# A change to a kernel

A Trainium2 kernel in raw Bass. Each change is traced through the code before it is run; then its result is given, and at the end why.

## The inputs

From the reference program:

~~~python
D_MODEL = 1024
BATCH = 1
SEQ = 256
DEPTH = 1
MEM_LEN = 256
DA_HEADS = 8
DA_HEAD_DIM = 64
DA_QK = DA_HEADS * 2 * DA_HEAD_DIM
DA_V = DA_HEADS * 2 * DA_HEAD_DIM
Q_BLOCK = 128
SSD_EXPAND = 2
SSD_INNER = SSD_EXPAND * D_MODEL
SSD_HEAD_DIM = 64
SSD_HEADS = SSD_INNER // SSD_HEAD_DIM
SSD_GROUPS = 4
SSD_HEADS_PER_GROUP = SSD_HEADS // SSD_GROUPS
SSD_STATE = 128
SSD_CONV = 4
SSD_CHUNK = 128
SSD_CONV_DIM = SSD_INNER + 2 * SSD_GROUPS * SSD_STATE
XA_HEADS = 4
XA_HEAD_DIM = D_MODEL // XA_HEADS
D_FF = 2816
N_BRANCH = 2
IN_SIZES = (DA_QK, DA_QK, DA_V, SSD_INNER, SSD_CONV_DIM, SSD_HEADS, N_BRANCH * D_MODEL)
IN_WIDTH = DA_QK + DA_QK + DA_V + SSD_INNER + SSD_CONV_DIM + SSD_HEADS + N_BRANCH * D_MODEL
NORM_EPS = 1e-6
SUBLN_EPS = 1e-5
HY_WIDTH = 512
HY_ORDER = 2
SHORT_CONV = 3
FILTER_EMB = 33
FILTER_HIDDEN = 64
DECAY_TARGET = 1e-2
FAST_DECAY = 0.3
SLOW_DECAY = 1.5
MIN_DECAY = math.log(DECAY_TARGET) / SLOW_DECAY
MLA_HEADS = 8
QK_NOPE = 64
V_DIM = 64
def setup_inputs(seed=0):
    out = dict(first_inputs(seed))
    for name, value in second_inputs(seed + 1).items():
        if name != "x":
            out[name + "_2"] = value
    return out
def setup_inputs(seed=0):
    import zlib
    import numpy as np
    out = dict(_drawn_inputs(seed))
    spreads = {}
    factors = {'ffn1_pre_g': 3.074,
     'ffn1_post_g': 4.753,
     'mix_post_g': 4.131,
     'b_gate': 8.0,
     'da_lambda_q1': 8.0,
     'da_subln_g': 6.563,
     'ssd_conv_b': 4.035,
     'ssd_norm_g': 5.479,
     'xa_pre_g': 4.973,
     'xa_post_g': 4.904,
     'mem_norm_g': 3.29,
     'ffn2_pre_g': 7.162,
     'ffn2_post_g': 8.0,
     'g_norm_2': 8.0,
     'b_gate_2': 21.402,
     'b_short_2': 8.0,
     'b_f1_2': 8.0,
     'freq_1_2': 8.0,
     'b_f2_2': 8.0,
     'freq_2_2': 8.0,
     'hy_bias_2': 5.097,
     'g_cq_2': 64.0,
     'w_uq_2': 3.772,
     'g_ckv_2': 64.0,
     'g_qn_2': 64.0,
     'g_kn_2': 64.0}
    for name, (base, spread) in spreads.items():
        noise = np.random.default_rng([zlib.crc32(name.encode()), seed]).standard_normal(out[name].shape)
        drawn = base * np.exp(spread * noise) if base else spread * noise
        out[name] = __import__('jax').numpy.asarray(drawn.astype(out[name].dtype))
    for name, factor in factors.items():
        out[name] = (out[name] * factor).astype(out[name].dtype)
    return out
~~~

## The kernel

This version passes the check below. Parts that the changes do not touch are left out, as marked.

~~~python
import math
from contextlib import ExitStack
import numpy as np
import concourse.bass as bass
from concourse import mybir
F32 = mybir.dt.float32
F32R = mybir.dt.float32r
I32 = mybir.dt.int32
ALU = mybir.AluOpType
ACT = mybir.ActivationFunctionType
AX = mybir.AxisListType
P = 128
SEQ = 256
# ... lines 14 to 25 left out
SSD_CONV = 4
# ... lines 27 to 30 left out
HY = 512
HY_TILES = HY // P
FILTER_EMB = 33
FILTER_HIDDEN = 64
# ... lines 35 to 40 left out
TURN_MID = float(np.float32(round((2 * math.pi - TURN_HI) * 2 ** 20) / 2 ** 20))
# ... lines 42 to 54 left out
    def add(stage, w, cols, kt=KD, row=0):
# ... lines 56 to 62 left out
    def plain(stage, w, at, n, width=256, kt=KD):
# ... lines 64 to 142 left out
MIXED = [slice(0, 2), slice(2, 4), slice(4, 6), slice(6, 7), slice(7, 8)]
Y_TURNS = [4, 5, 6, 7, 0, 1, 2, 3]
POST = ["ffn1_post_g", "mix_post_g", "xa_post_g", "ffn2_post_g"]
def shape_constants():
    i = np.arange(P)
    upper = (i[:, None] <= i[None, :]).astype(np.float32)
    strict = (i[:, None] > i[None, :]).astype(np.float32)
    causal = np.where(strict.T > 0, np.float32(-1e30), np.float32(0))
    mask = np.concatenate([causal, np.zeros((P, P), np.float32), causal], axis=1)
    square = np.concatenate([np.eye(P, dtype=np.float32), upper, strict, mask], axis=1)
    w = 2 * np.pi * (np.arange(SEQ) + 0.5) / (2 * SEQ)
    s = np.arange(SEQ)
    def tiles(m):
        return np.ascontiguousarray(m.reshape(-1, P, m.shape[1]).transpose(1, 0, 2).astype(np.float32))
    even, odd = s[0::2], s[1::2]
    low = w[0:P]
    ahead = np.concatenate([np.cos(even[:, None] * low), np.cos(odd[:, None] * low),
                            -np.sin(even[:, None] * low), -np.sin(odd[:, None] * low)], axis=1)
    back = np.concatenate([np.cos(low[:, None] * even), np.cos(low[:, None] * odd),
                           -np.sin(low[:, None] * even), -np.sin(low[:, None] * odd)], axis=1) / SEQ
    fold = ahead.copy()
    fold[0, 2 * P:3 * P] = -np.sin(SEQ * low)
    dft = np.concatenate([ahead, fold, back], axis=1).astype(np.float32)
    t = np.linspace(0.0, 1.0, SEQ, dtype=np.float32)[:, None]
    bands = (FILTER_EMB - 1) // 2
    f = np.linspace(1e-4, bands - 1, bands, dtype=np.float32)
    ang = np.float32(2.0 * np.pi / SEQ) * np.arange(SEQ, dtype=np.float32)[:, None] * f[None, :]
    emb = np.concatenate([t, np.cos(ang), -np.sin(ang)], axis=-1).astype(np.float32)
    deltas = np.abs(np.linspace(math.log(1e-2) / 1.5, math.log(1e-2) / 0.3, HY, dtype=np.float32))
    order = np.concatenate([s[-1:], odd, even])
    decay = np.exp(-t * deltas).astype(np.float32)
    decay = np.concatenate([decay[order[at:at + P]] for at in FOLD_AT], axis=1)
    inv = np.float32(10000.0) ** (-np.arange(0, QK_ROPE, 2, dtype=np.float32) / np.float32(QK_ROPE))
    rot = s.astype(np.float32)[:, None] * inv[None, :]
    rope = tiles(np.concatenate([np.cos(rot), np.sin(rot)], axis=1))
    return {"c_square": square, "c_dft": dft, "c_emb": np.ascontiguousarray(emb[order].T), "c_decay": decay, "c_rope": rope}
def program(nc, a, out):
    with ExitStack() as ctx:
        def sb(name, shape, dt=F32, scope=ctx):
            return scope.enter_context(nc.sbuf_tensor("sb_" + name, shape, dt))
        sems = {}
        def S(name):
            if name not in sems:
                sems[name] = ctx.enter_context(nc.semaphore("s_" + name))
            return sems[name]
        strict_r = sb("strict_r", [P, P], F32R)
        rstd = sb("rstd", [P, 16])
# ... lines 190 to 196 stand in the diff
        post_sum = sb("post_sum", [P, TOK])
        ssd_ssq = sb("ssd_ssq", [P, TOK, SSD_GROUPS])
        w_raw = [sb(f"w_raw{i}", [P, BLOCK]) for i in range(RING)]
        w_hi = [sb(f"w_hi{i}", [P, BLOCK], F32R) for i in range(STAGES)]
        w_lo = [sb(f"w_lo{i}", [P, BLOCK], F32R) for i in range(STAGES)]
        x = sb("x", [P, TOK, D])
        newton = sb("newton", [P, 3, 16])
        hT_hi = sb("hT_hi", [P, KD, SEQ], F32R)
        hT_lo = sb("hT_lo", [P, KD, SEQ], F32R)
        square = sb("square", [P, 6 * P])
        ident, upper, strict, causal = square[:, 0:P], square[:, P:2 * P], square[:, 2 * P:3 * P], square[:, 3 * P:]
        cols = sb("cols", [P, NCOLS])
        rows = sb("rows", [P, NROWS])
        c_ssq = sb("c_ssq", [P, 2, TOK])
        post_eps = sb("post_eps", [P, TOK])
# ... lines 212 to 218 left out
        def place(at, name, shape, dt=F32):
            with ExitStack() as here:
                places[0] += 1
                if at:
                    sb(f"before{places[0]}", [P, int(at * 256)], F32, here)
                return sb(name, shape, dt, here)
# ... lines 225 to 297 left out
        xa_q = place(16, "xa_q", [P, KD, SEQ])
        xa_xn = place(24, "xa_xn", [P, TOK, D])
        xa_p = place(24, "xa_p", [P, 2, 2, SEQ])
        xa_PT = place(28, "xa_PT", [P, 2, SEQ])
        xa_st = place(30, "xa_st", [P, 2, 4, 2])
        xa_hi = place(32, "xa_hi", [P, KD, SEQ], F32R)
        xa_lo = place(40, "xa_lo", [P, KD, SEQ], F32R)
        post_tmp = place(56, "post_tmp", [P, 512])
        mg_T = mg[:].rearrange("p k t -> p (k t)").rearrange("p (t d) -> p t d", t=TOK)
# ... lines 307 to 317 stand in the diff
                [place(64, "half10", [P, 2, HY]), place(100, "half11", [P, 2, HY])]]
        spec = place(84, "spec", [P, 2, 4, HY])
        gate2 = place(0, "gate2", [P, 16, SEQ])
        z_hy = place(16, "z_hy", [P, HY_TILES, SEQ])
        z_at = place(20, "z_at", [P, HY_TILES, SEQ])
        sec_xn = place(24, "sec_xn", [P, TOK, D])
        sec_hi = place(8, "sec_hi", [P, KD, SEQ], F32R)
        sec_lo = place(48, "sec_lo", [P, KD, SEQ], F32R)
        mv = place(24, "mv", [P, TOK, MLA_HEADS, V_DIM])
        dft_b = place(28, "dft_b", [P, 4, P])
        hy_half = place(30, "hy_half", [P, HY])
# ... lines 329 to 336 left out
        uT = place(44, "uT", [P, TOK, HY])
# ... lines 338 to 353 left out
        hy_re = place(32, "hy_re", [P, 2, HY])
        hy_im = place(100, "hy_im", [P, 2, HY])
# ... lines 356 to 374 left out
        def read(ins, key):
            ins.then_inc(bank_read[fills[key][0]], 1)
# ... lines 377 to 380 left out
        def _(pe):
# ... lines 382 to 395 left out
            def ends(ins, key):
                ins.then_inc(bank_full[fills[key][0]], 1)
# ... lines 398 to 413 left out
            def feature_products(o, b, tiles, a_hi, a_lo, kt=KD, width=256, at=0, ready=None, between=None, key=None):
                hi, lo = halves(b, kt, width)
                for i in range(tiles):
                    if between and i == 1:
                        between()
                    c = slice(at + i * P, at + (i + 1) * P)
# ... lines 420 to 428 left out
            def feature_block(key, b, tiles, a_hi, a_lo, kt=KD, width=256, bank=None, at=0, last=True, ready=None, between=None):
# ... lines 430 to 435 left out
                else:
                    ends(mm, key)
            def token_block(key, b, width, a_hi, a_lo, bank=None, ready=None):
                hi, lo = weights(b, KD, width)
                o = claim(key, b % 3 if bank is None else bank, b)
                for t in range(TOK):
                    c = slice(t * P, (t + 1) * P)
# ... lines 443 to 462 left out
            def last_block(key, b, a_hi, a_lo, at=None):
                hi, lo = weights(b, KD, 256)
                for t in range(TOK):
                    o = claim(f"{key}.{t}", at[t] if at else 7 if t else b % 3, b if t else None)
                    c = slice(t * P, (t + 1) * P)
                    for k in range(KD):
                        mm = product(o[:, 0:256], a_hi[:, k, c], a_lo[:, k, c], hi[:, k, :], lo[:, k, :], k == 0, k == KD - 1)
                    if t == 0:
                        ends(mm, f"{key}.{t}")
# ... lines 472 to 477 left out
            def raw_turn(n, landed):
                o = [claim(f"norm{n}.{i}", 3 + i) for i in range(5)]
                for t in range(TOK):
                    for i, group in enumerate(columns_of(n)):
# ... lines 482 to 486 left out
                        if t:
                            ends(mm, f"norm{n}.{i}")
# ... lines 489 to 493 left out
            def root_turn(n):
# ... lines 495 to 500 left out
                ends(mm, f"rb{n}")
            def mem_root_turn():
# ... lines 503 to 506 left out
                ends(mm, "mem_rb")
# ... lines 508 to 510 left out
            def norm_turn(n, src, turns):
                pe.wait_ge(S("xn_ready"), 2 * turns)
                for kp in range(KD // 2):
# ... lines 514 to 518 left out
                    ends(mm, f"norm{n}.{kp}")
# ... lines 520 to 545 left out
            def ffn_part(n, norm):
# ... lines 547 to 559 left out
                def down_block(c, turn=0, parts=(512,), all_three=False):
# ... lines 561 to 563 left out
                    for k in range(2):
                        pe.wait_ge(S("ffn_lo"), FF_TILES * (n - 1) + 2 * c + 1 + k + 2 * turn)
                        for i in range(4):
                            t, h = slice(i // 2 * P, (i // 2 + 1) * P), slice(i % 2 * 512, (i % 2 + 1) * 512)
# ... lines 568 to 570 left out
                            else:
                                for m, (a, w) in enumerate(((f["hi"], hi), (f["hi"], lo), (f["lo"], hi))):
                                    at = 0
                                    for width in parts if all_three or m == 2 else (512,):
                                        cut = slice(i % 2 * 512 + at, i % 2 * 512 + at + width)
                                        mm = pe.matmul(o[i][:, at:at + width], a[:, k, t], w[:, k, cut], start=False, stop=False)
                                        at += width
                            if c == PAIRS - 1 and k == 1 and i < 3:
                                ends(mm, f"down{n}.{i}")
# ... lines 580 to 609 left out
            def dt_turn():
# ... lines 611 to 615 left out
                ends(mm, "dtT")
            xbc, qkv, zb, gb = FIRST["xbc"], FIRST["qkv"], FIRST["z"], FIRST["gate"]
            def xbc_turn(i):
# ... lines 619 to 626 left out
                ends(mm, f"xT{i}")
# ... lines 628 to 633 left out
            def ssd_sums():
# ... lines 635 to 637 left out
                ends(pe.matmul(o[:, SSD_HEADS:2 * SSD_HEADS], strict, ssd_A[:, 0, :], start=True, stop=True), "sums")
                pe.wait_ge(S("strict_r"), 1)
            def ssd_unit(u):
                c, g = divmod(u, SSD_GROUPS)
                o = claim(f"cb{u}", 3)
                ends(pe.matmul(o[:, 0:P], ssd_bF[:, g, c * P:(c + 1) * P], ssd_cF[:, g, c * P:(c + 1) * P],
                               start=True, stop=True), f"cb{u}")
                for q in range(2):
# ... lines 646 to 648 left out
                    ends(pe.matmul(o[:], strict_r[:], ssd_uA_lo[:, q, :], start=False, stop=True), f"seg{u}.{q}")
                if c == 0:
                    pe.wait_ge(S("ssd_xdd"), 1)
                    o = claim(f"state{g}", 6)
                    ends(pe.matmul(o[:], ssd_bT[:, g, :], ssd_xdd[:, g * 512:(g + 1) * 512], start=True, stop=True),
                         f"state{g}")
            def ssd_diag(u):
                c, g = divmod(u, SSD_GROUPS)
# ... lines 657 to 662 left out
                ends(mm, f"diag{u}")
                if c:
                    wait_read(pe, f"state{g}")
                    o = claim(f"yoff{g}", 6)
                    ends(pe.matmul(o[:], ssd_cF[:, g, P:2 * P], ssd_state[:, g, :], start=True, stop=True), f"yoff{g}")
# ... lines 668 to 680 left out
            def da_scores(h):
                for j in range(2):
                    o = claim(f"das{h}.{j}", 3 + j)
                    r = slice(j * DA_DIM, (j + 1) * DA_DIM)
                    pe.matmul(o[:, 0:P], da_q[r, h, 0:P], da_k[r, h, 0:P], start=True, stop=True)
                    mm = pe.matmul(o[:, P:P + SEQ], da_q[r, h, P:SEQ], da_k[r, h, :], start=True, stop=True)
                    ends(mm, f"das{h}.{j}")
            def da_turn(h):
# ... lines 689 to 692 left out
                ends(mm, f"daT{h}")
            def da_out(h):
                wait_read(pe, f"daT{h}")
                o = claim(f"dao{h}", 6)
                e = slice(h * P, (h + 1) * P)
                pe.matmul(o[:, 0:P], da_PT[:, 0:P], da_v[:, 0, e], start=True, stop=True)
                pe.matmul(o[:, P:2 * P], da_PT[:, P:2 * P], da_v[:, 0, e], start=True, stop=False)
                ends(pe.matmul(o[:, P:2 * P], da_PT[:, 2 * P:3 * P], da_v[:, 1, e], start=False, stop=True), f"dao{h}")
            def y_turn(kp):
# ... lines 702 to 706 left out
                ends(mm, f"yT{kp}")
# ... lines 708 to 743 left out
            for i in range(8):
# ... lines 745 to 751 left out
                if i == 6:
                    pe.wait_ge(S("da_on"), 2)
                    for hp in range(4):
                        o = claim(f"oT{hp}", 3 + hp)
                        for j in range(2):
                            for t in range(TOK):
                                mm = turn(o[:, j * SEQ + t * P:j * SEQ + (t + 1) * P], da_o[:, 2 * hp + j, t, :])
                        ends(mm, f"oT{hp}")
            for hp in range(4):
                wait_read(pe, f"oT{hp}")
            def filter_hidden(i):
# ... lines 763 to 772 stand in the diff
                if i == 0:
                    pe.wait_ge(S("hid_sin"), 2)
# ... lines 775 to 782 stand in the diff
                    pe.wait_ge(S("folded"), 6)
                    pe.wait_ge(S("dft_f_in"), 16)
                o = claim(f"spec{n}.{i}", bank)
                src = kfil[:, i, 2 * n * HY:(2 * n + 1) * HY] if i < 2 else kdif[:, i - 2, n, :]
                ends(pe.matmul(o[:], dft_f[:, i, :], src, start=True, stop=True), f"spec{n}.{i}")
            for i in range(4):
                b = FIRST["attn_out"] + i
                if i < 3:
                    feature_block(f"attn{i}", b, 2, o_hi, o_lo)
# ... lines 792 to 813 left out
            def xa_scores(h):
# ... lines 815 to 821 left out
                ends(mm, f"xas{h}")
            def xa_turn(h):
# ... lines 824 to 828 left out
                ends(mm, f"xaT{h}")
            def xa_out(h):
# ... lines 831 to 837 left out
                ends(mm, f"xao{h}")
# ... lines 839 to 877 left out
            for i in range(4):
                feature_block(f"zz{i}", FIRST["z_hy"] + i, 2, hT_hi, hT_lo, ready=None if i else norm_done(6))
                if i == 2:
                    pe.wait_ge(S("c_ready"), 4)
                    for k in range(5):
# ... lines 883 to 887 left out
                        if k % 2 or k == 4:
                            ends(mm, f"cT{k // 2}")
# ... lines 890 to 905 left out
            def hyena_turn(n):
# ... lines 907 to 909 left out
                for e in range(2):
# ... lines 911 to 915 left out
                    ends(mm, f"uT{n}.{e}")
            def hyena_ahead(n, f):
                if n == 0 and f == 0:
                    pe.wait_ge(S("dft_ab_in"), 32)
                for e in range(2):
# ... lines 921 to 924 left out
                    ends(pe.matmul(o[:], dft_a[:, i, :], uT[:, e, :], start=True, stop=True), f"uf{n}.{i}")
            def hyena_back(n):
                for cp in range(2):
# ... lines 928 to 935 left out
                    ends(mm, f"yt{n}.{cp}")
            def head_turn(s):
                pe.wait_ge(S("mla_qk"), s + 1)
                for hp in range(4):
# ... lines 940 to 943 left out
                    ends(mm, f"mT{s}.{hp}")
            def mla_scores(h):
# ... lines 946 to 951 left out
                ends(mm, f"ms{h}")
            def mla_turn(h):
# ... lines 954 to 958 left out
                ends(mm, f"mPT{h}")
            def mla_out(h):
# ... lines 961 to 968 left out
                if h % 2:
                    ends(mm, f"mo{h // 2}")
            def at_turn(c, bank):
# ... lines 972 to 975 left out
                ends(mm, f"aT{c}")
# ... lines 977 to 1030 left out
            for half in range(2):
                hi, lo = weights(FIRST["out"] + half, KD // 2, 512)
                for t in range(TOK):
                    c = slice(t * P, (t + 1) * P)
# ... lines 1035 to 1043 left out
        def _(act):
# ... lines 1045 to 1050 left out
            def round_second(part):
                n = BLOCK // SECOND_PARTS
                c = slice(part * n, (part + 1) * n)
# ... lines 1054 to 1063 left out
            def copy(key, dst, src):
                read(act.activation(dst, src, ACT.Copy), key)
# ... lines 1066 to 1079 left out
            def ffn_part(n):
# ... lines 1081 to 1109 left out
                if n == 1:
                    post_gain(0, POST[0])
# ... lines 1112 to 1127 left out
                def mem_high(side):
                    act.wait_ge(S("mem_n"), 4 * side + 4)
                    k = slice(4 * side, 4 * side + 4)
# ... lines 1131 to 1174 left out
            for side in range(2):
                act.wait_ge(S("x_even"), 2 * side + 2)
                act.wait_ge(S("x_odd"), 2 * side + 2)
                k = slice(4 * side, 4 * side + 4)
# ... lines 1179 to 1188 left out
            act.dma_start(fcols[:], a["fcols"]).then_inc(S("small_in"), 16)
# ... lines 1190 to 1216 left out
            def last_tap(i):
# ... lines 1218 to 1220 left out
                for c in range(2):
                    ch = 2 * i + c
                    act.activation(ssd_conv[:, i % 2, c, :], o[:, c * SEQ:(c + 1) * SEQ], ACT.Identity,
                                   scale=col("ssd_conv_w", SSD_CONV * ch + SSD_CONV - 1),
                                   bias=col("ssd_conv_b", ch)).then_inc(S("conv_tap"), 1)
# ... lines 1226 to 1240 left out
            for i in range(12):
# ... lines 1242 to 1248 left out
                if i == 0:
                    o = full(act, "sums")
                    act.activation(ssd_ecs[:], o[:, 0:SSD_HEADS], ACT.Exp).then_inc(S("ssd_ecs"), 1)
                    read(act.activation(ssd_decay[:], o[:, SSD_HEADS:2 * SSD_HEADS], ACT.Exp), "sums")
                if 1 <= i <= 8:
                    u = i - 1
                    for q in range(2):
# ... lines 1256 to 1258 left out
                        read(act.activation(ssd_L[:, q, :], o[:], ACT.Exp), f"seg{u}.{q}")
# ... lines 1260 to 1262 left out
            post_gain(1, POST[1])
            act.wait_ge(S("lam_dot"), 2)
            act.activation(da_lam[:, 2:4], da_lam[:, 0:2], ACT.Exp).then_inc(S("lam_exp"), 1)
            def da_exps(h):
# ... lines 1267 to 1269 left out
                for j in range(2):
                    for q in range(2):
                        c = slice(0, P) if q == 0 else slice(P, P + SEQ)
                        ins = act.activation(da_p[:, j, c], da_s[:, j, c], ACT.Exp, bias=da_st[:, 1, 2 * j + q:2 * j + q + 1],
# ... lines 1274 to 1295 left out
            def gate_bias(i):
                o = full(act, f"gate{i}")
                for c in range(2):
                    ins = act.activation(mix_gate[:, 2 * i + c, :], o[:, c * SEQ:(c + 1) * SEQ], ACT.Identity,
                                         bias=col("b_gate", 2 * i + c))
                read(ins, f"gate{i}")
# ... lines 1302 to 1338 left out
            for i in range(8):
                after(FIRST["ssd_out"] + i)
                if i in (0, 1):
                    da_exps(i + 6)
                if i in (3, 4):
                    da_rows(i + 3)
                if i in (2, 3):
                    da_columns(i + 4)
                if i == 6:
                    for hp in range(4):
# ... lines 1349 to 1361 stand in the diff
                act.wait_ge(S("mixed"), i + 1)
                act.activation(mixed_hi[:, c, :], mg[:, c, :], ACT.Copy).then_inc(S("mixed_hi"), 1)
                if i == 0:
                    hidden_sin(0)
            after(FIRST["attn_out"] + 3)
            act.activation(late_hi[:], mem_T[:], ACT.Copy).then_inc(S("late_hi"), 1)
            hidden_sin(1)
            act.dma_start(decay[:].rearrange("p w d -> p (w d)"), a["c_decay"]).then_inc(S("decay_in"), 16)
            act.dma_start(bias_row[:], a["hy_bias"].unsqueeze(0)).then_inc(S("bias_in"), 16)
            out_part("mix_out", "mix", 1)
            def taps(i):
                t, c = divmod(i, 4)
                o = full(act, f"taps{i}")
                copy(f"taps{i}", kfil[:, t, c * HY:(c + 1) * HY], o[:])
            def spectrum(i):
                n, f = divmod(i, 4)
# ... lines 1378 to 1384 left out
            post_gain(2, POST[2])
# ... lines 1386 to 1390 left out
            def xa_exps(h):
# ... lines 1392 to 1395 left out
                for q in range(2):
                    ins = act.activation(xa_p[:, h % 2, q, :], o[:, q * SEQ:(q + 1) * SEQ], ACT.Exp, bias=xa_st[:, h % 2, 1, q:q + 1],
                                         scale=xa_r[:, q:q + 1], accum_out=xa_st[:, h % 2, 2, q:q + 1])
                read(ins, f"xas{h}")
# ... lines 1400 to 1424 left out
            for i in range(6):
                taps(i)
# ... lines 1427 to 1429 left out
            for i in range(6, 8):
                taps(i)
            post_gain(3, POST[3])
# ... lines 1433 to 1451 left out
            read(token_scale(cq[:, :, 0:256], two(o)), "cq0")
            after(FIRST["cq"])
            o = full(act, "ckv")
            read(token_scale(ckv, two(o)), "ckv")
# ... lines 1456 to 1460 left out
            read(token_scale(k_rope, two(o)[:, :, P:P + QK_ROPE]), "cq1")
# ... lines 1462 to 1474 left out
            for i in range(4):
                o = full(act, f"zz{i}")
                read(act.activation((z_hy if i < 2 else z_at)[:, 2 * (i % 2):2 * (i % 2) + 2, :], two(o), ACT.Silu), f"zz{i}")
# ... lines 1478 to 1496 left out
            for t in range(TOK):
                for h in range(0, 1024, 512):
                    o = full(act, f"ukv.{t}.{h}")[:].rearrange("p (h c) -> p h c", h=4)
                    heads = slice(h // P, h // P + 4)
# ... lines 1501 to 1509 left out
            def centre_tap(i):
                o = full(act, f"hy{i}")
                for c in range(2):
                    ch = 2 * i + c
                    act.activation(hyF[:, ch, :], o[:, c * SEQ:(c + 1) * SEQ], ACT.Identity, scale=col("w_short_2", 3 * ch + 1),
                                   bias=col("b_short_2", ch)).then_inc(S("hy_mid"), 1)
# ... lines 1516 to 1534 left out
            def mla_exps(h):
# ... lines 1536 to 1539 left out
                for q in range(2):
                    ins = act.activation(m_p[:, h % 2, q, :], o[:, q * SEQ:(q + 1) * SEQ], ACT.Exp, bias=m_st[:, 1, q:q + 1],
                                         scale=m_rs[:, q * MLA_HEADS + h:q * MLA_HEADS + h + 1],
                                         accum_out=m_sum[:, q, h:h + 1])
                read(ins, f"ms{h}")
            def gate_rows(i):
                o = full(act, f"gg{i}")
                for c in range(2):
                    ins = act.activation(gate2[:, 2 * i + c, :], o[:, c * SEQ:(c + 1) * SEQ], ACT.Identity,
                                         bias=col("b_gate_2", 2 * i + c))
                read(ins, f"gg{i}")
# ... lines 1551 to 1557 left out
            for i in range(MLA_HEADS + 2):
# ... lines 1559 to 1573 left out
                if i >= 8:
                    for j in range(8):
                        wait_read(act, f"gg{j}")
                    c = slice(8 * (i - 8), 8 * (i - 7))
# ... lines 1578 to 1596 left out
        def _(dve):
# ... lines 1598 to 1602 left out
            ts, tt, stt = dve.tensor_scalar, dve.tensor_tensor, dve.scalar_tensor_tensor
# ... lines 1604 to 1609 left out
            def low_second(part):
                n = BLOCK // SECOND_PARTS
                c = slice(part * n, (part + 1) * n)
# ... lines 1613 to 1624 left out
            def inverse_root(dst, sums, n, width, eps, eps_tile=None):
                v, h, q = (newton[:, i, 0:n] for i in range(3))
                if eps_tile is None:
                    link(ts(v, sums, 1.0 / width, eps, ALU.mult, ALU.add))
                else:
                    link(stt(v, sums, 1.0 / width, eps_tile, ALU.mult, ALU.add))
                link(ts(dst.bitcast(I32), v.bitcast(I32), -0.5, float(0x5F3759DF), ALU.mult, ALU.add))
# ... lines 1632 to 1636 left out
                link(ts(q, h, 0.375, 1.25, ALU.mult, ALU.add))
# ... lines 1638 to 1645 left out
            def row_scale(src, dst, root):
                for t in range(TOK):
                    ts(dst[:, t, :], src[:, t, :], root[:, t:t + 1], None, ALU.mult).then_inc(S("xn_ready"), 1)
# ... lines 1649 to 1652 left out
            def ffn_root(n):
                row_root(n, xr[:])
                ts(post_eps[:], newton[:, 0, 0:2], EPS, None, ALU.mult).then_inc(S("root"), 1)
            def norm_low(n, gain, hi, lo):
                for i, group in enumerate(columns_of(n)):
# ... lines 1658 to 1662 left out
                    read(ins, f"norm{n}.{i}")
# ... lines 1664 to 1666 left out
            def fold_decay(t, way, n=slice(0, 2)):
                if way == 0:
                    for i in range(4 * t, 4 * t + 4):
                        wait_read(dve, f"taps{i}")
                    dve.wait_ge(S("decay_in"), 16)
                src = fold_ways(t, n)[way]
                link(tt(src, src, decay[:, FOLD[t][way], :].unsqueeze(1).to_broadcast([P, src.shape[1], HY]), ALU.mult))
            def fold_difference(t, n=slice(0, 2)):
# ... lines 1675 to 1678 left out
                else:
                    link(dif)
                    ts(kdif[0:1, t], behind[0:1], -1.0, None, ALU.mult).then_inc(S("folded"), 2)
# ... lines 1682 to 1695 left out
            def ffn_part(n):
# ... lines 1697 to 1741 left out
                if n == 1:
# ... lines 1743 to 1746 left out
                    def mem_low(side):
                        dve.wait_ge(S("mem_hi"), side + 1)
                        k = slice(4 * side, 4 * side + 4)
# ... lines 1750 to 1759 left out
                else:
                    first, second = slice(0, 1), slice(1, 2)
# ... lines 1762 to 1776 left out
                for i in (1, 0, 3, 2):
                    t, h = i // 2, slice(i % 2 * 512, (i % 2 + 1) * 512)
# ... lines 1779 to 1782 left out
                    read(stt(f["xn"][:, t, h], o[:], 0.5, post_g[:, h], ALU.mult, ALU.mult), key)
# ... lines 1784 to 1786 left out
            def residual(i_post, keys, y, last):
# ... lines 1788 to 1790 left out
                for t, c in ((0, slice(0, D)), (1, slice(0, D // 2)), (1, slice(D // 2, D))):
                    stt(x[:, t, c], y[:, t, c], rstd[:, 2 + t:3 + t], x[:, t, c], ALU.mult, ALU.add).then_inc(S("x_ready"), 1)
                dve.wait_ge(S("x_ready"), X_READY[i_post])
            def out_part(stage, key, i_post):
                dve.wait_ge(S("post_g_in"), 16 * (i_post + 1))
                for i in range(3):
                    dve.wait_ge(S("post_ssq"), POST_SSQ[i_post - 1] + i + 1)
                    o = banks[fills[f"{key}{i}"][0]]
                    c = slice(i * 256, (i + 1) * 256)
                    g = post_g[:, c].unsqueeze(1).to_broadcast([P, TOK, 256])
                    read(tt(mg_T[:, :, c], two(o), g, ALU.mult), f"{key}{i}")
                    low_after(FIRST[stage] + i)
                link(dve.tensor_reduce(post_sum[:], post_ssq[:, :, 0:3], AX.X, ALU.add))
                link(ts(post_sum[:], post_sum[:], 1.0 / D, EPS, ALU.mult, ALU.add))
                c = slice(3 * 256, 4 * 256)
                for t in range(TOK):
                    dve.wait_ge(S("post_ssq"), POST_SSQ[i_post - 1] + 4 + t)
                    o = banks[fills[f"{key}3.{t}"][0]]
                    read(tt(mg_T[:, t, c], o[:, 0:256], post_g[:, c], ALU.mult), f"{key}3.{t}")
# ... lines 1810 to 1814 left out
            for k in range(1, KD, 2):
                dve.wait_ge(S(f"xT_in{k // (KD // FIRST_PARTS)}"), 16)
                ts(hT[:, k, :], hT[:, k, :], first_g[:, k:k + 1], None, ALU.mult).then_inc(S("x_odd"), 1)
            for side in range(2):
                dve.wait_ge(S("x_hi"), side + 1)
                k = slice(4 * side, 4 * side + 4)
# ... lines 1821 to 1832 left out
            def causal_conv(i):
                key, dst, taps = f"xbc{i}", ssd_conv[:, i % 2], SSD_CONV
                dve.wait_ge(S("conv_tap"), 2 * i + 2)
                o = banks[fills[key][0]]
                for c in range(2):
                    ch = 2 * i + c
                    u, v = o[:, c * SEQ:(c + 1) * SEQ], dst[:, c, :]
                    for j in range(1, taps):
                        ins = stt(v[:, j:SEQ], u[:, 0:SEQ - j], col("ssd_conv_w", taps * ch + taps - 1 - j), v[:, j:SEQ],
                                  ALU.mult, ALU.add)
                        if c == 0 or j < taps - 1:
                            link(ins)
                read(ins, key)
            def time_step(part):
                e, u, ln, c5 = ssd_dtt[:, 2], ssd_dtt[:, 3], ssd_dtt[:, 4], ssd_dtt[:, 5]
                if part == 0:
                    o = full(dve, "dtT")
                    read(tt(ssd_dtt[:, 0].rearrange("p (t h) -> p t h", t=TOK),
# ... lines 1851 to 1853 left out
                    link(ts(ssd_dtt[:, 1], ssd_dtt[:, 0], -1.0, None, ALU.mult))
                    tt(ssd_dtt[:, 1], ssd_dtt[:, 1], ssd_dtt[:, 0], ALU.min).then_inc(S("dt_abs"), 1)
                elif part == 1:
                    dve.wait_ge(S("dt_exp"), 2)
                    ts(u, e, 1.0, None, ALU.add).then_inc(S("dt_one"), 1)
                    dve.wait_ge(S("dt_one"), 1)
                    link(ts(c5, u, -1.0, None, ALU.add))
# ... lines 1861 to 1873 left out
            def ssd_inputs(c, half):
                h, e = slice(half * 16, half * 16 + 16), slice(half * 1024, half * 1024 + 1024)
# ... lines 1876 to 1886 left out
            def ssd_steps(u):
                c, g = divmod(u, SSD_GROUPS)
# ... lines 1889 to 1894 left out
            def ssd_rows(u, between=None):
                c, g = divmod(u, SSD_GROUPS)
# ... lines 1897 to 1902 left out
                read(tt(ys, o[:], ssd_t[:], ALU.add), f"diag{u}")
                wait_read(dve, f"diag{u}")
                if c:
                    o = full(dve, f"yoff{g}")
                    read(tt(th, o[:].rearrange("p (h d) -> p h d", d=64), each(ssd_ecs[:, 8 * g:8 * g + 8], 64), ALU.mult),
# ... lines 1908 to 1919 left out
            for i in range(1, 10):
                if i <= 8:
# ... lines 1922 to 1925 left out
                    read(tt(ssd_cb[:], o[:, 0:P], upper, ALU.mult), f"cb{u}")
# ... lines 1927 to 1943 left out
            ts(sub_g[:], col("da_subln_g"), 1.0 - LAM_INIT, None, ALU.mult).then_inc(S("sub_g"), 1)
            dve.wait_ge(S("lam_exp"), 1)
            link(tt(da_lam[:, 0:1], da_lam[:, 3:4], da_lam[:, 2:3], ALU.subtract))
            link(ts(da_lam[:, 0:1], da_lam[:, 0:1], -LAM_INIT, None, ALU.add))
            def da_max(h):
                for j in range(2):
                    key = f"das{h}.{j}"
                    o = full(dve, key)
                    read(tt(da_s[:, j, :], o[:, 0:384], causal, ALU.add), key)
# ... lines 1953 to 1957 left out
                ts(da_st[:, 1, :], da_st[:, 0, :], -DA_DIM ** -0.5, None, ALU.mult).then_inc(S("da_max"), 1)
            def da_probs(h):
                dve.wait_ge(S("da_exp"), 4 * h + 4)
                link(dve.reciprocal(da_st[:, 3, :], da_st[:, 2, :]))
                link(ts(da_st[:, 3, 2:4], da_st[:, 3, 2:4], da_lam[:, 0:1], None, ALU.mult))
                if h:
                    full(dve, f"daT{h - 1}")
                for q in range(2):
                    c = slice(0, P) if q == 0 else slice(P, P + SEQ)
                    link(ts(da_P[:, c], da_p[:, 0, c], da_st[:, 3, q:q + 1], None, ALU.mult))
                    stt(da_P[:, c], da_p[:, 1, c], da_st[:, 3, 2 + q:3 + q], da_P[:, c], ALU.mult, ALU.add)\
                        .then_inc(S("da_P"), 1)
            def y_low(kp):
# ... lines 1971 to 1977 left out
                read(ins, f"yT{kp}")
            for i in range(16):
                if i < 8:
                    o = full(dve, f"z{i}")
                    read(dve.tensor_copy(ssd_z[:, :, i * 256:(i + 1) * 256], two(o)), f"z{i}")
                if i == 11:
                    dve.wait_ge(S("ssd_ssq"), TOK * SSD_GROUPS)
                    inverse_root(rstd[:, 0:8], ssd_ssq[:].rearrange("p t g -> p (t g)"), 8, SSD_INNER // SSD_GROUPS, SUB_EPS)
                    for t in range(TOK):
                        for g in range(SSD_GROUPS):
                            c = slice(g * 512, (g + 1) * 512)
                            ts(ssd_y[:, t, c], ssd_y[:, t, c], rstd[:, 4 * t + g:4 * t + g + 1], None, ALU.mult)\
# ... lines 1990 to 2015 left out
            for i in range(8):
                o = full(dve, f"ssd{i}")
                g = mix_gate[:, 8 + i, :]
                read(tt(g, o[:, 0:SEQ], g, ALU.mult), f"ssd{i}")
# ... lines 2020 to 2027 left out
                    o_norm()
                if i == 6:
                    for hp in range(4):
                        dve.wait_ge(S("o_hi"), hp + 1)
                        o = banks[fills[f"oT{hp}"][0]]
                        c = slice(2 * hp, 2 * hp + 2)
                        read(stt(o_lo[:, c, :], two(o), sub_g[:, 0:1], f32(o_hi[:, c, :]), ALU.mult, ALU.subtract), f"oT{hp}")
            dve.wait_ge(S("mix_gate"), 2)
# ... lines 2036 to 2045 stand in the diff
                link(stt(r, turns, -TURN_HI, arg, ALU.mult, ALU.add))
                link(stt(r, turns, -TURN_MID, r, ALU.mult, ALU.add))
                link(stt(r, turns, -TURN_LO, r, ALU.mult, ALU.add))
                ts(arg, r, PI_BELOW, -PI_BELOW, ALU.min, ALU.max).then_inc(S("hid_arg"), 1)
            for i, c in enumerate(MIXED):
                key = f"attn{i}" if i < 3 else f"attn3.{i - 3}"
                o = full(dve, key)
                n = c.stop - c.start
                branch = o[:, 0:n * SEQ].rearrange("p (t c) -> p t c", t=n)
                read(tt(mix_gate[:, c, :], branch, mix_gate[:, c, :], ALU.mult), key)
# ... lines 2056 to 2071 left out
            link(ts(xa_r[:], xr[:], XA_DIM ** -0.5, None, ALU.mult))
# ... lines 2073 to 2079 left out
            def softmax_scale(key, st, p, sem):
                wait_read(dve, key)
                link(dve.reciprocal(st[:, 3, :], st[:, 2, :]))
                for q in range(2):
                    ts(p[:, q, :], p[:, q, :], st[:, 3, q:q + 1], None, ALU.mult).then_inc(S(sem), 1)
# ... lines 2085 to 2088 left out
            def xa_low(h):
                dve.wait_ge(S("xo_hi"), h + 1)
                o = banks[fills[f"xao{h}"][0]]
                read(tt(xa_lo[:, 2 * h:2 * h + 2, :], two(o), f32(xa_hi[:, 2 * h:2 * h + 2, :]), ALU.subtract), f"xao{h}")
# ... lines 2093 to 2122 left out
            for t in range(TOK):
                ts(cq[:, t, :], cq[:, t, :], rstd[:, 4 + t:5 + t], None, ALU.mult).then_inc(S("c_ready"), 1)
                ts(ckv[:, t, :], ckv[:, t, :], rstd[:, 6 + t:7 + t], None, ALU.mult).then_inc(S("c_ready"), 1)
# ... lines 2126 to 2129 left out
            for k in range(5):
# ... lines 2131 to 2135 left out
                if k % 2 or k == 4:
                    read(ins, f"cT{k // 2}")
# ... lines 2138 to 2170 left out
            def centred_conv(i):
# ... lines 2172 to 2179 left out
                read(ins, key)
            low_after(FIRST["uq"] + 1)
            head_sums(0)
            link(ts(m_rs[:], rstd[:], QK_DIM ** -0.5, None, ALU.mult))
# ... lines 2184 to 2198 left out
            def hyena_fold(n, f):
                wait_read(dve, f"uf{n}.{2 * f}")
                o = full(dve, f"uf{n}.{2 * f + 1}")
                if f:
# ... lines 2203 to 2205 left out
                    read(tt(hy_im[:, 1, :], o[:], hy_half[:], ALU.subtract), f"uf{n}.3")
                else:
                    tt(hy_re[:, 0, :], hy_half[:], o[:], ALU.add)
                    read(tt(hy_re[:, 1, :], hy_half[:], o[:], ALU.subtract), f"uf{n}.1")
# ... lines 2210 to 2226 left out
            def hyena_gate(n):
                for cp in range(2):
# ... lines 2229 to 2233 left out
                    read(tt(v, y, gate, ALU.mult), key)
# ... lines 2235 to 2239 left out
            def at_scale(c):
                wait_read(dve, f"ms{2 * c + 1}")
                heads = slice(2 * c, 2 * c + 2)
                link(dve.reciprocal(m_rec[:, :, heads], m_sum[:, :, heads]))
                o = full(dve, f"mo{c}")
                read(tt(at_tok[:], o[:, 0:SEQ].rearrange("p (t h d) -> p t h d", t=TOK, h=2),
                        m_rec[:, :, heads].unsqueeze(3).to_broadcast([P, TOK, 2, V_DIM]), ALU.mult), f"mo{c}")
            def at_gate(c):
                o = full(dve, f"aT{c}")
                read(tt(z_at[:, c, :], o[:, 0:SEQ], z_at[:, c, :], ALU.mult), f"aT{c}")
# ... lines 2250 to 2256 left out
            def wide_gate(i, first):
                for p in range(2):
# ... lines 2259 to 2262 left out
                    if first:
                        read(tt(m, two(o), g, ALU.mult), key)
                    else:
                        read(tt(g, two(o), g, ALU.mult), key)
# ... lines 2267 to 2342 left out
            c = slice(3 * 256, D)
# ... lines 2344 to 2347 left out
        def _(sp):
            n = KD // FIRST_PARTS
            for b, parts in ((0, FIRST_PARTS), (1, SECOND_PARTS), (2, 1)):
                for part in range(parts):
# ... lines 2352 to 2354 left out
                    c = slice(part * (BLOCK // parts), (part + 1) * (BLOCK // parts))
# ... lines 2356 to 2377 left out
            c = slice(3 * 256, D)
# ... lines 2379 to 2382 left out
def kernel(**inputs):
    import concourse.bacc as bacc
    from concourse.bass_utils import run_bass_kernel_spmd
    given = {name: np.asarray(value) for name, value in inputs.items()}
    arrays = {"x": given["x"][0], "mem": given["mem"][0]}
    for n in ("x", "mem"):
        arrays[n + "T"] = arrays[n].T.reshape(KD, P, SEQ).transpose(1, 0, 2).reshape(P, KD * SEQ)
    stream = np.zeros((NBLOCK, P, BLOCK), np.float32)
    for n, (_, w, first, kt, columns) in enumerate(BLOCKS):
        rows = given[w][0][first:first + kt * P].reshape(kt, P, -1).transpose(1, 0, 2)
        width = sum(c for _, c in columns)
        part = stream[n, :, 0:kt * width].reshape(P, kt, width)
        at = 0
        for c, m in columns:
            part[:, :, at:at + m] = rows[:, :, c:c + m]
            at += m
    arrays["w"] = stream
    def over_partitions(v):
        v = v.reshape(-1, v.shape[-1])
# ... lines 2402 to 2410 stand in the diff
    nc = bacc.Bacc("TRN2", target_bir_lowering=False, num_devices=1)
    a = {n: nc.dram_tensor(f"in_{n}", v.shape, mybir.dt.from_np(v.dtype), kind="ExternalInput").ap()
         for n, v in arrays.items()}
    out = nc.dram_tensor("out", (SEQ, D), F32, kind="ExternalOutput").ap()
    program(nc, a, out)
    r = run_bass_kernel_spmd(nc, [{f"in_{n}": v for n, v in arrays.items()}], core_ids=[0])
    return r.results[0]["out"].reshape(1, SEQ, D)
~~~

## The check

Each version is built for the chip and then run in the instruction-level simulator with its race detector on. The run must end, and the outputs must be finite and agree with the reference within bounds. A version can fail by a data race, a semaphore race, a deadlock, NaN or inf, wrong values, a read of memory that it has not written, or a refusal by the build. The simulator fills memory that was never written with NaN and refuses most reads of bytes that still belong to an earlier tile.

## Change 1, to the kernel above

~~~diff
--- before.py
+++ after.py
@@ -190,7 +190,7 @@
         m_ssq = sb("m_ssq", [P, TOK * MLA_HEADS])
         xr = sb("xr", [P, TOK])
         xa_r = sb("xa_r", [P, TOK])
-        fcols = sb("fcols", [FILTER_HIDDEN, 4])
+        fcols = sb("fcols", [2 * FILTER_HIDDEN, 4])
         sub_g = sb("sub_g", [P, 1])
         ssq = sb("ssq", [P, TOK])
         post_ssq = sb("post_ssq", [P, TOK, 4])
@@ -307,11 +307,11 @@
         decay = place(58, "decay", [P, 3, HY])
         bias_row = place(64, "bias_row", [1, 2, HY])
         kfil = place(68, "kfil", [P, TOK, 4 * HY])
-        w_f3 = place(84, "w_f3", [FILTER_HIDDEN, 4 * HY])
-        hid = place(92, "hid", [FILTER_HIDDEN, 4, SEQ + 1])
-        fil_t = place(96.125, "fil_t", [FILTER_HIDDEN, 2, SEQ + 1])
+        w_f3 = place(84, "w_f3", [2 * FILTER_HIDDEN, 2 * HY])
+        hid = place(92, "hid", [2 * FILTER_HIDDEN, 4, SEQ + 1])
+        fil_t = place(96.125, "fil_t", [2 * FILTER_HIDDEN, 2, SEQ + 1])
         emb = place(98.25, "emb", [FILTER_EMB, SEQ + 1])
-        w_f12 = place(99.375, "w_f12", [FILTER_HIDDEN, 2, FILTER_HIDDEN])
+        w_f12 = place(88, "w_f12", [FILTER_HIDDEN, 2, 2 * FILTER_HIDDEN])
         kdif = place(92, "kdif", [P, 2, 2, HY])
         dft_f = place(56, "dft_f", [P, 4, P])
         half = [[place(0, "half00", [P, 2, HY]), place(4, "half01", [P, 2, HY])],
@@ -763,10 +763,11 @@
                 o = claim(f"hid{i}", 7)
                 if i == 0:
                     pe.wait_ge(S("filter_in"), 3 * 16)
-                    mm = pe.matmul(o[0:FILTER_HIDDEN, 0:SEQ + 1], w_f12[0:FILTER_EMB, 0, :], emb[:, :], start=True, stop=True)
+                    mm = pe.matmul(o[0:FILTER_HIDDEN, 0:SEQ + 1], w_f12[0:FILTER_EMB, 0, 0:FILTER_HIDDEN], emb[:, :],
+                                   start=True, stop=True)
                 else:
                     pe.wait_ge(S("hid_sin"), 1)
-                    mm = pe.matmul(o[0:FILTER_HIDDEN, 0:SEQ + 1], w_f12[:, 1, :], hid[:, 1, :], start=True, stop=True)
+                    mm = pe.matmul(o[:, 0:SEQ + 1], w_f12[:, 1, :], hid[0:FILTER_HIDDEN, 1, :], start=True, stop=True)
                 ends(mm, f"hid{i}")
             def filter_taps(i, bank):
                 t, c = divmod(i, 4)
@@ -775,8 +776,9 @@
                     pe.wait_ge(S("w_f3_in"), 16)
                 o = claim(f"taps{i}", bank)
                 at = FOLD_AT[FOLD[t][c % 2]]
-                ends(pe.matmul(o[:], hid[:, 3, at:at + P], w_f3[:, c * HY:(c + 1) * HY], start=True, stop=True),
-                     f"taps{i}")
+                n, way = divmod(c, 2)
+                r = slice(way * FILTER_HIDDEN, (way + 1) * FILTER_HIDDEN)
+                ends(pe.matmul(o[:], hid[r, 3, at:at + P], w_f3[r, n * HY:(n + 1) * HY], start=True, stop=True), f"taps{i}")
             def filter_spectrum(j, bank):
                 n, i = divmod(j, 4)
                 if j == 0:
@@ -1349,13 +1351,14 @@
                         o = full(act, f"oT{hp}")
                         act.activation(o_hi[:, 2 * hp:2 * hp + 2, :], two(o), ACT.Copy, scale=sub_g[:, 0:1])\
                             .then_inc(S("o_hi"), 1)
-            act.dma_start(w_f12[0:FILTER_EMB, 0, :], a["w_f1_2"]).then_inc(S("filter_in"), 16)
+            act.dma_start(w_f12[0:FILTER_EMB, 0, 0:FILTER_HIDDEN], a["w_f1_2"]).then_inc(S("filter_in"), 16)
             act.dma_start(w_f12[:, 1, :], a["w_f2_2"]).then_inc(S("filter_in"), 16)
             act.dma_start(emb[:], a["c_emb"]).then_inc(S("filter_in"), 16)
             act.dma_start(w_f3[:], a["w_f3_2"]).then_inc(S("w_f3_in"), 16)
             def hidden_sin(i):
                 act.wait_ge(S("hid_arg"), i + 1)
-                act.activation(hid[:, 2 * i + 1, :], hid[:, 2 * i, :], ACT.Sin).then_inc(S("hid_sin"), 1)
+                n = (i + 1) * FILTER_HIDDEN
+                act.activation(hid[0:n, 2 * i + 1, :], hid[0:n, 2 * i, :], ACT.Sin).then_inc(S("hid_sin"), 1)
             for i, c in enumerate(MIXED):
                 if i < 3:
                     after(FIRST["attn_out"] + i)
@@ -2036,10 +2039,11 @@
             for i in range(8):
                 wait_read(dve, f"ssd{i}")
             def hidden_arg(i):
-                arg, turns, r = hid[:, 2 * i, :], fil_t[:, 0, :], fil_t[:, 1, :]
+                n = (i + 1) * FILTER_HIDDEN
+                arg, turns, r = hid[0:n, 2 * i, :], fil_t[0:n, 0, :], fil_t[0:n, 1, :]
                 o = full(dve, f"hid{i}")
-                bias, freq = fcols[:, 2 * i:2 * i + 1], fcols[:, 2 * i + 1:2 * i + 2]
-                read(ts(arg, o[0:FILTER_HIDDEN, 0:SEQ + 1], bias, freq, ALU.add, ALU.mult), f"hid{i}")
+                bias, freq = fcols[0:n, 2 * i:2 * i + 1], fcols[0:n, 2 * i + 1:2 * i + 2]
+                read(ts(arg, o[0:n, 0:SEQ + 1], bias, freq, ALU.add, ALU.mult), f"hid{i}")
                 wait_read(dve, f"hid{i}")
                 link(ts(turns, arg, 1.0 / (2 * math.pi), ROUND, ALU.mult, ALU.add))
                 link(ts(turns, turns, -ROUND, None, ALU.add))
@@ -2402,9 +2406,13 @@
         return v.reshape(v.shape[0], -1, P).transpose(2, 1, 0).reshape(P, -1)
     arrays["cols"] = np.concatenate([over_partitions(given[n][0]) for n in COLS], axis=1)
     arrays["rows"] = np.concatenate([given[n][0].reshape(1, -1) for n in ROWS], axis=1)
-    arrays["fcols"] = np.stack([given[n][0] for n in ("b_f1_2", "freq_1_2", "b_f2_2", "freq_2_2")], axis=1)
-    for n in POST + ["w_f1_2", "w_f2_2", "w_f3_2"]:
-        arrays[n] = given[n][0].reshape(1, -1) if n in POST else given[n][0]
+    fcols = np.stack([given[n][0] for n in ("b_f1_2", "freq_1_2", "b_f2_2", "freq_2_2")], axis=1)
+    arrays["fcols"] = np.concatenate([fcols, fcols], axis=0)
+    arrays["w_f1_2"] = given["w_f1_2"][0]
+    arrays["w_f2_2"] = np.concatenate([given["w_f2_2"][0]] * 2, axis=1)
+    arrays["w_f3_2"] = given["w_f3_2"][0].reshape(FILTER_HIDDEN, 2, 2, HY).transpose(2, 0, 1, 3).reshape(2 * FILTER_HIDDEN, 2 * HY)
+    for n in POST:
+        arrays[n] = given[n][0].reshape(1, -1)
     arrays["hy_bias"] = given["hy_bias_2"][0]
     arrays.update(shape_constants())
     arrays = {n: np.ascontiguousarray(v) for n, v in arrays.items()}
~~~

### Trace

1. The hunks, in order.
 - `fcols` goes from 64 to 128 partitions, still 4 columns.
 - `w_f3` goes from [64, 2048] to [128, 1024] at 84. `hid` and `fil_t` go to 128 partitions at the same addresses. `w_f12` becomes [64, 2, 128] and moves from 99.375 to 88.
 - PE `filter_hidden`: layer 0 takes a sliced `w_f12`; layer 1 now writes all 128 partitions of bank 7.
 - PE `filter_taps`: operands come from row half `way` and column block `n`.
 - ACT: the w_f1 DMA destination is sliced, and `hidden_sin` covers n = 64 and then n = 128 partitions.
 - DVE `hidden_arg`: the same n is applied to `arg`, `turns`, `r`, the bias, the frequency and the PSUM read.
 - Host: `fcols` is doubled by rows, `w_f2_2` is doubled by columns, and `w_f3_2` is rearranged. The POST loop is reduced to POST.

2. Addresses in KiB per partition (`place` pads `at*256` fp32, so `at` is in KiB).
 - `w_f3`: 1024*4 = 4096 B, 84 to 88. It was 8192 B, 84 to 92.
 - `w_f12`: 2*128*4 = 1024 B, 88 to 89.
 - `hid`: 4*257*4 = 4112 B, 92 to 96.016. `fil_t`: 2056 B, 96.125 to 98.133. `emb`: 1028 B, 98.25 to 99.254.
 No two of these overlap. The pad 88*256 is an integer. The permanent `fcols` keeps 16 B per partition, since the free size is unchanged, so no space total grows.

3. Does `w_f12` at 88 meet an earlier or later tenant that its old place avoided? Bytes 88 to 92 on partitions 0..63 were written by the old w_f3 DMA. That DMA sits in the same run of four ACT DMAs, with no wait between them, so the w_f12 DMAs have the same predecessors as that write had. The last read of `w_f12` is the `hid1` matmul. The old w_f3 stayed live in those bytes until taps 7, which is later. `spec` (84 to 100) overwrites them only with results of spectrum matmuls, which follow every tap. The new life is a subset of the old one, and the suspicion closes on the placement of the old `w_f3`.

4. What about partitions 64..127 of `w_f3`, `hid` and `fil_t`, which are newly occupied? A tensor placed there starts at partition 0, and its full-height accesses were already ordered against the old writes to rows 0..63. Only an instruction touching rows 64..127 alone could escape. The printed ones are the j=1 `da_scores` matmuls on `da_q[r, h, ...]`. MATMULs complete in program order on PE, and the DMAs come after `full(act, f"oT{hp}")` for hp=0..3, whose turns are issued after every `da_out`. So those reads are finished. The tenants declared in lines 225 to 297 are left out and cannot be listed.

5. Later overwriters of the upper rows: `kdif` at 92 to 100 is [P, ...] and covers `hid[:, 3]` (95.01 to 96.016). All eight old taps read rows 0..63 of it, so the `kdif` writes had to be ordered after taps 7. Now the even c read the lower rows and the odd c the upper ones, at the same issue positions. Taps 7 has c=3, way=1 and is still the last reader. The taps' completion and read counts are unchanged, so the same chain covers the upper rows.

6. Layer 0 by hand: `w_f12[0:33, 0, 0:64]` against `emb` [33, 257] gives o[0:64, 0:257]. The DMA source is (33, 64) and its destination slice is 33 x 64. Three increments of 16 meet `3 * 16`. DVE i=0 has n=64, reads o[0:64] and `fcols[0:64, 0:2]`, and writes `hid[0:64, 0]`. ACT writes `hid[0:64, 1]`. Everything read has been written.

7. Layer 1: `w_f12[:, 1, :]` is [64, 128] and `hid[0:FILTER_HIDDEN, 1, :]` is [64, 257]. Both start at partition 0; K=64, M=128, N=257, which is 1028 B of a 2048 B bank. The host `w_f2_2` is (64, 128) with two equal halves, so PSUM row 64+j equals row j. DVE i=1 has n=128, reads o[0:128], and takes `fcols[0:128, 2:4]`, whose doubled rows carry b_f2 and freq_2 for both halves. `turns` and `r` are written over 128 rows before they are read. ACT has n=128 and writes `hid[0:128, 3]`. Columns 0 and 1 on rows 64..127 stay unwritten: is either read? The matmul takes `hid[0:FILTER_HIDDEN, 1, :]`, and the taps take column 3 only. Neither reads them.

8. Operand rules on DVE: the first `ts` reads PSUM once with SBUF pointer scalars. The `stt` steps have two SBUF inputs, both starting at partition 0, so the different-quadrant hazard in the Trainium skill's VectorE page does not arise. The dtypes stay fp32. The middle steps of the chain that stand in the diff use only `arg`, `turns` and `r`, so their height follows.

9. Tap values. Host: w[k, (2n+way)*512+d] reshaped to (64, n, way, 512) and transposed (2, 0, 1, 3) lands at row way*64+k, column n*512+d.
 - i=0: c=0, n=0, way=0, rows 0..63, columns 0..511, original block 0.
 - i=1: c=1, n=0, way=1, rows 64..127, columns 0..511, original block 1.
 - i=6: t=1, c=2, n=1, way=0, columns 512..1023, block 2.
 - i=7: c=3, n=1, way=1, block 3.
 `at` still uses `c % 2`, which equals `way`, and the upper hid rows are copies of the lower ones. Each product equals the old one. ACT copies into `kfil[:, t, c*HY...]` as before.

10. Row tiles: odd taps use array rows 64..127 and even taps rows 0..63. The PSUM page warns that two TensorE writes from different row tiles into one bank can collide. Could taps i and i+1 share a bank? The banks passed in are in left-out lines. Each tap goes through `claim(f"taps{i}", bank)`, and each is a single matmul filling the whole bank with its own `full` and `read` pair. `read` increments `bank_read`, the counter kept for reuse. Reuse of a bank would then follow an ACT copy that itself waited for the matmul. The body of `claim` is left out. Stationary and moving operands both start at partition 64, a legal row position.

11. Names: `n` in `hidden_arg`, `hidden_sin` and `filter_taps` is local, and the MIXED loop's own `n` is untouched. In `filter_taps`, c is used in `at` and in `divmod(c, 2)` without being rebound. In `kernel`, `w_f1_2`, `w_f2_2`, `w_f3_2` and every POST name are still placed in `arrays`. The `hid_arg` and `hid_sin` counts remain one per layer. The `w_f3` DMA is 128 x 1024 on both sides and still adds 16. `hid1` claims bank 7 as before; its upper rows start with `start=True` and are read by the same `ts`.

12. Weighing: no printed line gives a fault. The riskiest new access is the odd tap reading `hid[64:128, 3]` and `w_f3[64:128]`. It is closed by `hid_sin` >= 2 after the n=128 activation, and by `w_f3_in` >= 16 on the 128-row DMA. The remaining doubt is unseen tenants of the upper rows and the tap banks. The forecast is that the version passes.

Verdict before the run: it passes the check (chance of passing: 93 in 100).

### Result

The version passed the check. It also gave the right result on a Trainium2 chip.

## Why change 1 passed

A near version failed with a data race:

~~~text
RaceCondition: Single-core race (core 0)
WRITE(sb_w_f12) without proper synchronization with prior op WRITE(sb_post_g) that updates s_post_g_in to 32, but this WRITE only waited on s_post_g_in >= 16. Both are SDMA packets (numbered per (queue, engine) ring, over the whole run, in the order their producers registered them): prior is packets on HWDGE queue of Activation (qActDynamicHW) engines 0,1,2,3,4,5,6,7,8,9,10,11,12,13,14,15 (#8 on engine 0); current is packets on HWDGE queue of Activation (qActDynamicHW) engines 0,1,2,3,4,5,6,7,8,9,10,11,12,13,14,15 (#10 on engine 0): the two DMAs spray these bytes over their engines differently [cut]
[cut]
~~~

From that version to this one:

~~~diff
--- before.py
+++ after.py
@@ -312,5 +312,5 @@
         fil_t = place(96.125, "fil_t", [2 * FILTER_HIDDEN, 2, SEQ + 1])
         emb = place(98.25, "emb", [FILTER_EMB, SEQ + 1])
-        w_f12 = place(99.375, "w_f12", [FILTER_HIDDEN, 2, 2 * FILTER_HIDDEN])
+        w_f12 = place(88, "w_f12", [FILTER_HIDDEN, 2, 2 * FILTER_HIDDEN])
         kdif = place(92, "kdif", [P, 2, 2, HY])
         dft_f = place(56, "dft_f", [P, 4, P])
~~~

The easiest place to break was the address of `w_f12`. Before the change it held 2*64*4 = 512 B, so `place(99.375, ...)` ended at 99.875. Widened to `[FILTER_HIDDEN, 2, 2 * FILTER_HIDDEN]` it holds 1024 B and would end at 100.375 there.

The near version kept 99.375. Its message names the write of `sb_w_f12` against the DMA into `sb_post_g` that raises `s_post_g_in` to 32, of which the later write had waited only for 16. That DMA is likely the one of `post_gain(1, POST[1])`. The declaration of `post_g` is not printed. That it starts at 100 is an inference from the old end at 99.875 and the new overlap.

Both DMAs are on the Activation queue. The message says they spray the bytes differently over the engines, and the Trainium skill's page on DMA says that the same queue does not order two DMAs; only the full completion count does. That rule decides the near version.

`w_f12 = place(88, "w_f12", ...)` keeps the tensor at 88 to 89. `w_f3` is now 4096 B and ends at 88, and `hid` starts at 92. The old `w_f3` covered 84 to 92 on the same 64 partitions and was filled in the same run of ACT DMAs, so earlier tenants there had to be ordered before that write. The DMAs of `w_f12` may spray over the engines differently from the old one; that the order holds for them too is shown by the pass.

The trace in hindsight. Step 3 decided it: it compared `w_f12` at 88 with the old `w_f3` in the same bytes, and step 2 showed that the new neighbours are disjoint. 

The trace never computed what staying at 99.375 would do: 99.375 + 1 = 100.375. It ranked the odd taps as the riskiest access rather than the move.

Steps 4, 5 and 10 rested partly on left-out lines: the tenants declared there, the wait before the `kdif` writes, the banks given to the taps and the body of `claim`. The pass settles these for the checker, and the right result on the chip agrees with it.

To carry over. When a tensor at a hand-set address is widened, add its new byte size to that address and compare the end with the next tenant. If it is moved, check that a DMA into the new bytes is ordered after earlier users, and after an earlier DMA's write by a full completion count, since sharing a queue does not order two DMA writes of the same bytes.
